# A change to a kernel

A Trainium2 kernel in raw Bass. Each change is traced through the code before it is run; then its result is given, and at the end why.

## The inputs

From the reference program:

~~~python
D_MODEL = 1024
BATCH = 1
SEQ = 1024
DEPTH = 2
GRID_W = 64
HEAD_DIM = 64
BLOCK = 128
A_HEADS = 8
A_KV = 2
B_HEADS = 8
B_KV = 2
WINDOW = 128
C_HEADS = 16
NA_ROWS = 8
NA_COLS = 16
MEM_LEN = 256
M_HEADS = 4
M_HEAD_DIM = 128
MEM_W = M_HEADS * M_HEAD_DIM
REL_BUCKETS = 32
REL_MAX_DIST = 128
ROPE_THETA = 10000.0
EPS = 1e-6
MIX_EVEN = A_HEADS * HEAD_DIM + B_HEADS * HEAD_DIM + MEM_W
MIX_ODD = C_HEADS * HEAD_DIM + MEM_W
SPLIT_EVEN = [A_HEADS * HEAD_DIM, A_KV * HEAD_DIM, A_KV * HEAD_DIM,
              B_HEADS * HEAD_DIM, B_KV * HEAD_DIM, B_KV * HEAD_DIM,
              MEM_W, MIX_EVEN]
SPLIT_ODD = [C_HEADS * HEAD_DIM, C_HEADS * HEAD_DIM, C_HEADS * HEAD_DIM,
             MEM_W, MIX_ODD]
IN_EVEN = sum(SPLIT_EVEN)
IN_ODD = sum(SPLIT_ODD)
N_EVEN = (DEPTH + 1) // 2
N_ODD = DEPTH // 2
DEPTH_2 = 1
N_MIXERS = 4
POOL_WINDOWS = (2, 4, 8, 16)
POOL_GROUP = D_MODEL // len(POOL_WINDOWS)
S5_GROUP = 16
S5_GROUPS = D_MODEL // S5_GROUP
S5_STATE = 64
def setup_inputs(seed=0):
    out = dict(first_inputs(seed))
    for name, value in second_inputs(seed + 1).items():
        if name != "x":
            out[name + "_2"] = value
    return out
def setup_inputs(seed=0):
    import zlib
    import numpy as np
    out = dict(_drawn_inputs(seed))
    spreads = {}
    factors = {'norm_gain': 5.195,
     'mem_norm_gain': 8.0,
     'q_norm_a': 8.0,
     'k_norm_a': 8.0,
     'sink_b': 8.0,
     'rel_bias': 3.097,
     'norm_mix_g_2': 4.008,
     'norm_ffn_g_2': 4.763,
     'pool_b_2': 6.988,
     'ffn_conv_b_2': 8.0}
    for name, (base, spread) in spreads.items():
        noise = np.random.default_rng([zlib.crc32(name.encode()), seed]).standard_normal(out[name].shape)
        drawn = base * np.exp(spread * noise) if base else spread * noise
        out[name] = __import__('jax').numpy.asarray(drawn.astype(out[name].dtype))
    for name, factor in factors.items():
        out[name] = (out[name] * factor).astype(out[name].dtype)
    return out
~~~

## The kernel

This version passes the check below. Parts that the changes do not touch are left out, as marked.

~~~python
import math
from contextlib import ExitStack
import numpy as np
import concourse.bass as bass
from concourse import mybir
F = mybir.dt.float32
R = mybir.dt.float32r
ALU = mybir.AluOpType
ACT = mybir.ActivationFunctionType
AX = mybir.AxisListType
S = 1024
DM = 1024
# ... lines 13 to 15 left out
HID = 2816
HT_TILES = HID // 128
C_G0, C_G1, C_MEMG, C_FING, C_MIXG, C_FFNG, C_POOLB, C_POOLS = (8 * i for i in range(8))
C_CB = 64
C_CW = C_CB + 2 * HT_TILES
NCOL = C_CW + 3 * 2 * HT_TILES
NRAW, NSPL = 3, 6
MEM_UNITS, MEM_RAW = 32, 7
B_S, B_PT, B_O, B_X = 2, 4, 6, 7
Y_BANKS, X_BANKS, Z_BANKS = ((1, 3), (5, 7)), (4, 6), (2, 0)
PLAIN = 8
GROUPS = ((0, 4), (8, 4), (16, 3))
# ... lines 28 to 33 left out
        self.sem, self.n = sem, 0
    def add(self, k=1):
        self.n += k
        return self.n
# ... lines 38 to 40 left out
    def wait_ge(self, signal, value):
        if value > self.met.get(id(signal), 0):
            self.met[id(signal)] = value
            self.e.wait_ge(signal.sem, value)
class Half:
    def __init__(self, first, tiles, n, width, bank, last, rhs, kind, to):
        self.first, self.tiles, self.n, self.width, self.bank = first, tiles, n, width, bank
        self.last, self.rhs, self.kind, self.to = last, rhs, kind, to
        self.k0 = [sum(tiles[:j]) for j in range(len(tiles))]
        self.no = self.ea = self.ed = self.va = self.vd = self.vt = self.vp = 0
class Norm:
    def __init__(self, src, n, stat, base, bank, second=None):
        self.src, self.n, self.stat, self.base, self.bank, self.second = src, n, stat, base, bank, second
        self.acc = [0, 0]
        self.var2 = self.var3 = self.rstd2 = 0
        self.sums = self.var = self.rstd = self.bcast = 0
        self.nd, self.nh, self.lo = [0] * 8, [0] * 8, [0] * 8
        self.col = self.ring = self.dst = None
        self.before = []
class Chunk:
    def __init__(self, no, layer, i, kind, j, q_slot, kv_slot, keys, wants, slots, wide, bias, sink):
        self.no, self.layer, self.i, self.kind, self.j = no, layer, i, kind, j
        self.q_slot, self.kv_slot, self.keys, self.wants = q_slot, kv_slot, keys, wants
        self.n_slots, self.cols = slots
        self.wide, self.bias, self.sink = wide, bias, sink
# ... lines 66 to 68 left out
        self.gate = [0, 0]
# ... lines 70 to 73 left out
        self.c, self.pp, self.h, self.x, self.t, self.no = c, pp, h, x, 2 * pp + x, no
# ... lines 75 to 78 left out
        self.slot = 0
# ... lines 80 to 83 left out
        both = [k for k in self.span[0] if k in self.span[1]]
# ... lines 85 to 98 left out
        self.c, self.pp, self.no, self.fin, self.yc, self.pv, self.rec = c, pp, no, fin, yc, pv, rec
# ... lines 100 to 103 left out
        self.hi, self.xb, self.lo = pa + 1, pa + 2, pp + 1
# ... lines 105 to 110 left out
        self.j, self.base, self.n, self.first, self.tiles = j, base, n, first, tiles
# ... lines 112 to 115 left out
        self.kind, self.at, self.group, self.unit, self.x = kind, at, group, unit, x
        self.g0, self.n = group if group else (0, 4)
        self.raw, self.landed, self.place = {}, {}, {}
        self.sums, self.post = {}, {}
class Product:
    def __init__(self, quad, i, no):
        self.quad, self.i, self.no = quad, i, no
        self.first = i in (0, 1, 3)
        u, x = quad.unit % 2, quad.x
        self.bank = (Y_BANKS[u][x], X_BANKS[x], Y_BANKS[u][x], Z_BANKS[x], Y_BANKS[u][x], Z_BANKS[x], Y_BANKS[u][x])[i]
        self.post = self.lo = self.before = self.ready = None
# ... lines 127 to 129 left out
        self.stored = {}
def build(nc, d):
    ctx = ExitStack()
    with ctx:
        def sb(name, shape, dt=F):
            return ctx.enter_context(nc.sbuf_tensor(name, shape, dt))
        def signal(name):
            return Signal(ctx.enter_context(nc.semaphore(name)))
        HT = sb("HT", [128, 2, 8, S], R)
        X = sb("X", [128, 8, S])
# ... lines 140 to 143 left out
        PY = sb("PY", [128, 3584])
# ... lines 145 to 148 left out
        SG = sb("SG", [128, S])
        EO = sb("EO", [128, 3200])
        ID = sb("ID", [128, 128])
        ON = sb("ON", [128, 1])
        MH = sb("MH", [128, 1])
        COL = sb("COL", [128, NCOL])
        ST = sb("ST", [128, 8, 4])
        RD = sb("RD", [128, 2, 2, 2])
        RW = sb("RW", [128, 256])
        SK = sb("SK", [128, 8])
# ... lines 159 to 164 stand in the diff
        PS = ctx.enter_context(nc.psum_tensor("PS", [128, 8, 512], F))
        RAW = [WR[:, i, :] for i in range(NRAW)] + [PY[:, 1024:1536], PY[:, 1536:2048], F1[:, :], SG[:, 0:512]]
# ... lines 167 to 172 left out
        BT = [EO[:, 768 * i:768 * i + 768] for i in range(4)]
# ... lines 174 to 180 left out
        PW = 528
# ... lines 182 to 191 stand in the diff
            return ap.bitcast(F)
        def moving(b, part, k):
            if b in (0, 1, 5):
                a = 512 if b == 5 else 0
                return HT[:, part, (0 if b == 0 else 4) + k, a:a + 512]
            o = 4096 * (2, 3, 4, 6).index(b) + 2048 * part + 512 * k
            return QKV[:, o:o + 512]
# ... lines 199 to 204 left out
        def halves(ap, h):
            return ap[:, 512 * h:512 * h + 512]
# ... lines 207 to 212 left out
        def q_at(slot, part, a=0, b=S):
            o = slot * 2048 + part * 1024
            return QKV[:, o + a:o + b]
        def k_at(slot, x, part, a=0, b=S):
# ... lines 217 to 245 left out
        d_bias, d_tab, d_out, d_mkv = (signal(n) for n in ("d_bias", "d_tab", "d_out", "d_mkv"))
        s_init = signal("s_init")
        s_whi, s_wlop, s_wlov, s_wused = (signal(n) for n in ("s_whi", "s_wlop", "s_wlov", "s_wused"))
# ... lines 249 to 252 left out
        s_sq, s_acc, s_sums, s_var, s_pow, s_bcast = (signal(n) for n in ("s_sq", "s_acc", "s_sums", "s_var", "s_pow", "s_bcast"))
        s_nd, s_nh, s_nlp, s_nlv = (signal(n) for n in ("s_nd", "s_nh", "s_nlp", "s_nlv"))
# ... lines 255 to 261 stand in the diff
        d_room = [signal(f"d_room{i}") for i in range(len(ROOM))]
        d_uroom = [signal(f"d_uroom{i}") for i in range(len(UROOM))]
        d_h = [signal(f"d_h{i}") for i in range(4)]
        d_t = [signal(f"d_t{i}") for i in range(2)]
        d_xt = [signal(f"d_xt{i}") for i in range(8)]
        steps = []
# ... lines 268 to 274 stand in the diff
            for pieces, kn, n in us:
# ... lines 276 to 306 left out
        def ahead(i):
            while at["split"] < min(i + NSPL - 1 + (4 if at["deep"] else 0), len(subs)):
                no = at["split"]
                split_place(no)
                u = subs[no][0]
# ... lines 312 to 318 stand in the diff
        def w_cols(src, k0, kn, cols):
# ... lines 320 to 357 left out
        f1, rope_end = {"after": (s_flip, 0)}, [0, 0]
# ... lines 359 to 510 left out
        def proj(name, us, kind, to, rhs, width=S, apart=False, only=None):
# ... lines 512 to 515 left out
                h = Half(first, tiles, n, w, at["bank"] % 2, n == nh - 1 or only is not None, rhs, kind, to)
# ... lines 517 to 587 left out
        def half_of(n):
            return lambda c: X[:, c, 512 * n:512 * n + 512]
# ... lines 590 to 1024 left out
        for _ in range(6):
# ... lines 1026 to 1030 left out
        for _ in closing:
            pass
        for _ in norm_split(mem_norm, C_MEMG, mem_at, MRING, [], [(d_mem[1], 16)] * 8):
            pass
# ... lines 1035 to 1041 stand in the diff
            yield
            for c in range(8):
# ... lines 1044 to 1082 left out
        def even_tail():
# ... lines 1084 to 1086 left out
            side = l1_first()
# ... lines 1088 to 1090 left out
            flush_acc()
            for _ in side:
# ... lines 1093 to 1099 stand in the diff
                yield
            yield from close(fin[n])
# ... lines 1102 to 1142 left out
            before = [(s_pp, blocks[n, 7].lo), (s_pm, s_pm.n)] + (ffn[0].lo[4:] if n == 1 else [])
            yield from norm_split(ffn[n], C_FFNG, ht_half(n), HRING, before, [(s_px, s_px.n)] * 8)
# ... lines 1145 to 1154 stand in the diff
        def turn_sums():
            for k in range(4):
# ... lines 1157 to 1172 stand in the diff
            u = pool_first[n, g] = add_units([w_cols(d["pool_w"][g], 0, 2, [(0, 256)])])[0]
            def later(c, px):
                yield
                yield
                yield
# ... lines 1178 to 1183 stand in the diff
                    c = 2 * g + o
# ... lines 1185 to 1192 left out
                        yield
# ... lines 1194 to 1205 stand in the diff
                yield
# ... lines 1207 to 1214 left out
                if n == 0:
# ... lines 1216 to 1218 left out
                    u.stored[b] = (d_h[p.buf], d_h[p.buf].add(16))
                    half_free[p.buf] = [u.stored[b]]
# ... lines 1221 to 1228 stand in the diff
                else:
                    yield
                    yield from half_pair(u, x_parts[u.i], p)
            def gen():
# ... lines 1233 to 1235 left out
                for i in range(len(p.tiles)):
# ... lines 1237 to 1243 left out
                    if i < len(p.tiles) - 1:
                        yield
# ... lines 1246 to 1252 stand in the diff
                else:
                    p.val = tail_val[n]
                defer(leave_half())
            tasks.append((f"half{j}{base}{n}", gen, 4))
        def half_pair(u, px, py):
            a, b, c = u.tiles
            X1, Y1 = halves(X[:, a, :], 0), halves(X[:, a, :], 1)
            x, y = (s_fd, px.product), (s_fd, py.product)
            for _ in pair_sums(u, (X1, HBUF[px.buf]), (Y1, HBUF[py.buf]), (X[:, b, :], d_xt[b]), (X[:, c, :], d_xt[c]), [x, y, u.fetched], tile_free[b], tile_free[c]):
                half_free[px.buf] = [u.t1, u.t3]
                yield
            tile_free[a] = [u.t1, u.t4]
            tile_free[b], tile_free[c] = [u.stored[3], u.stored[4]], [u.stored[2], u.stored[6]]
            u.stored[5] = (d_h[py.buf], d_h[py.buf].add(16))
            half_free[py.buf] = [u.t2, u.t3, u.stored[5]]
            put("u store", [HBUF[py.buf]], u.i, STORED_AT[5], d_h[py.buf], [y])
        def pair_sums(u, xs, ys, first, second, need, after1, after2):
            u.t1, u.t3 = (s_uv, s_uv.add()), (s_up, s_up.add())
            put("u sums", halves(first[0], 0), xs[1], xs[0], halves(first[0], 1), ys[1], xs[1], need + after1)
            yield
            u.t2, u.t4 = (s_uv, s_uv.add()), (s_up, s_up.add())
            put("u sums", halves(second[0], 0), ys[1], halves(first[0], 0), halves(second[0], 1), ys[0], halves(second[0], 0), after2 + [u.t1], [u.t2])
            yield
            yield
            u.stored[3] = u.stored[4] = (first[1], first[1].add(16))
            put("u store", [first[0]], u.i, 1, first[1], [u.t1, u.t3])
            yield
            u.stored[2] = u.stored[6] = (second[1], second[1].add(16))
            put("u store", [second[0]], u.i, 3, second[1], [u.t2, u.t4])
        def odd_last(first_rest, second_out):
# ... lines 1283 to 1288 left out
            for i in range(2 * PLAIN):
# ... lines 1290 to 1295 stand in the diff
        for group in GROUPS:
# ... lines 1297 to 1300 left out
        for no, p in enumerate(run):
            p.no = no
        entered = (HT_TILES - PLAIN) // 2
        wanted = [(m, which) for unit in units_of for m, which in
                  [(unit[0], A11), (unit[1], A11)] + [(unit[x], w) for x in (0, 1) for w in (A21, A22, ADD, A12)]]
        rooms, urooms, places, later = [], [], [], []
        u_wanted, u_ready, u_landed = [], {}, {}
        x_at = {}
# ... lines 1309 to 1369 left out
        def soon(t, step):
            later.append((t, step))
        def post(p):
            m, i, t = p.quad, p.i, p.no
# ... lines 1374 to 1405 stand in the diff
                then()
# ... lines 1407 to 1447 stand in the diff
                weigh(p)
            start = {}
            for g, (g0, k) in enumerate(GROUPS):
# ... lines 1451 to 1462 stand in the diff
                    p.ready = [ffn[p.i == 5].lo[k + (0 if p.i == 0 else 4)] if p.i in (0, 1, 5) else turned[p.i, k] for k in range(4)]
# ... lines 1464 to 1469 left out
                    weigh(run[t + n - 1])
# ... lines 1471 to 1508 stand in the diff
                else:
                    after_ = lambda a=after, s_=u.stored[b]: list(a) + [s_]
                put("u load", u.i, b, r, after_)
        def split_hidden(g, b, i, no):
            r, landed = u_landed[g, b, i]
            hi = (s_uh, s_uh.add())
# ... lines 1515 to 1522 stand in the diff
            for oc in range(8):
                rows_out(f"p1{oc}0", fin[0], oc, none)
            side = mixed(0)
# ... lines 1526 to 1529 left out
            other = mixed(1)
# ... lines 1531 to 1546 left out
        env0.update(last=even_last, tail=even_tail)
        env1.update(before=l1_second(), last=odd_last, tail=odd_tail)
        next(even)
        for i, _ in enumerate(first_norm()):
# ... lines 1551 to 1560 left out
        for _ in even:
# ... lines 1562 to 1567 left out
        for _ in odd:
# ... lines 1569 to 1572 left out
        for i, (u, _, _) in enumerate(subs):
# ... lines 1574 to 1585 left out
        def tensor_program(e):
# ... lines 1587 to 1601 left out
            for kind, *of in steps:
# ... lines 1603 to 1751 left out
                elif kind == "bcast":
# ... lines 1753 to 1756 left out
                    else:
                        w.wait_ge(s_pow, nm.rstd)
                    for b, o in [(nm.bank, 4)] + ([(nm.bank + 2, 12)] if both else []):
                        w.wait_ge(*until[b])
                        for t in range(nm.n // 128):
                            m = e.transpose(PS[:, b, 128 * t:128 * t + 128], nm.stat[:, o + t:o + t + 1].to_broadcast([128, 128]), ID[:, :])
                    m.then_inc(s_bcast.sem, 1)
# ... lines 1764 to 1769 stand in the diff
                    for k in (0, 1):
                        w.wait_ge(s_pp, blocks[n, 2 * g + k].lo)
                    w.wait_ge(*until[bank])
                    cols, sl = slice(128 * o, 128 * o + 128), slice(512 * n, 512 * n + 512)
                    three(PS[:, bank, :], h0[:, cols], l0[:, cols], HT[:, 0, 2 * g, sl], HT[:, 1, 2 * g, sl], True, False)
                    three(PS[:, bank, :], h1[:, cols], l1_[:, cols], HT[:, 0, 2 * g + 1, sl], HT[:, 1, 2 * g + 1, sl], False, True).then_inc(s_pm.sem, 1)
# ... lines 1776 to 1809 left out
        def scalar_program(e):
            w = Waits(e)
            def act(out, in_, func=ACT.Copy, **more):
                return e.activation(out, in_, func, **more)
# ... lines 1814 to 1820 left out
            for kind, *of in steps:
# ... lines 1822 to 1972 left out
                elif kind == "half leave":
                    p, n = of
                    ps, T = PS[:, p.bank, :], HBUF[p.buf]
                    col = p.j + (HT_TILES if p.base else 0)
# ... lines 1977 to 1979 left out
                    if n == 0:
# ... lines 1981 to 1986 stand in the diff
                    act(HBUF[p.buf], HBUF[p.buf], ACT.Silu).then_inc(s_fa.sem, 1)
                elif kind == "turn split":
                    src, b, k, base, _, _ = of
                    w.wait_ge(s_tv, base + 8)
                    act(moving(b, 0, k), src).then_inc(s_ta.sem, 1)
# ... lines 1992 to 1998 left out
                elif kind == "post":
# ... lines 2000 to 2005 left out
                    act(p.out, PS[:, p.bank, :]).then_inc(s_ga.sem, 1)
                elif kind == "centre":
# ... lines 2008 to 2014 stand in the diff
                    w.wait_ge(*need)
                    act(X[:, t, :], X[:, t, :], ACT.Silu).then_inc(s_ga.sem, 1)
                elif kind == "u split":
                    src, landed, b, k, no, _, _ = of
                    w.wait_ge(*landed)
                    w.wait_ge(s_gm, no)
                    act(moving(b, 0, k), src).then_inc(s_uh.sem, 1)
        def vector_program(e):
# ... lines 2023 to 2044 left out
            for kind, *of in steps:
# ... lines 2046 to 2277 left out
                elif kind == "block diff":
# ... lines 2279 to 2287 left out
                    e.scalar_tensor_tensor(out=X[:, c, sl], in0=X[:, c, sl], scalar=COL[:, C_FING + c:C_FING + c + 1],
                                           in1=PS[:, B_S + n, :], op0=ALU.mult, op1=ALU.mult).then_inc(s_pd.sem, 1)
                elif kind == "half conv":
                    p, n = of
                    ps, T = PS[:, p.bank, :], HBUF[p.buf]
                    col = C_CW + p.j + (HT_TILES if p.base else 0)
# ... lines 2294 to 2303 stand in the diff
                    p, n = of
                    w.wait_ge(s_fa, p.silu)
                    w.wait_ge(s_fd, p.val.freed)
                    e.tensor_tensor(HBUF[p.buf], HBUF[p.buf], HBUF[p.val.buf], ALU.mult).then_inc(s_fd.sem, 1)
                elif kind == "turn raws":
# ... lines 2309 to 2316 stand in the diff
                    e.tensor_tensor(x1, x2, x1, ALU.subtract).then_inc(s_tv.sem, 1)
                    e.tensor_tensor(x2, y2, x2, ALU.subtract).then_inc(s_tv.sem, 1)
                    w.wait_ge(s_tv, base + 6)
                    e.tensor_tensor(y2, y2, x1, ALU.subtract).then_inc(s_tv.sem, 1)
                    w.wait_ge(s_tv, base + 7)
# ... lines 2322 to 2330 stand in the diff
                        w.wait_ge(sig, value)
                    e.tensor_tensor(out, a, b, ALU.subtract).then_inc(s_uv.sem, 1)
# ... lines 2333 to 2343 left out
                elif kind == "post":
# ... lines 2345 to 2350 left out
                    e.tensor_tensor(p.out, p.out, PS[:, p.bank, :], ALU.add).then_inc(s_gd.sem, 1)
                elif kind == "taps":
# ... lines 2353 to 2366 stand in the diff
                        w.wait_ge(*hi)
                        e.tensor_tensor(moving(b, 1, k), src, f32(moving(b, 0, k)), ALU.subtract).then_inc(s_ulv.sem, 1)
                elif kind == "pool mm":
                    n, g, o, _, bank, _ = of
# ... lines 2371 to 2375 left out
        def gpsimd_program(e):
# ... lines 2377 to 2380 left out
            for kind, *of in steps:
# ... lines 2382 to 2433 left out
                elif kind == "block lo":
# ... lines 2435 to 2440 left out
                    e.tensor_tensor(HT[:, 1, b.c, sl], DSET[b.k][:, :], f32(HT[:, 0, b.c, sl]), ALU.subtract).then_inc(s_pp.sem, 1)
                elif kind == "block history":
                    b, = of
                    for sig, value in b.after:
                        w.wait_ge(sig, value)
# ... lines 2446 to 2456 stand in the diff
                        w.wait_ge(sig, value)
                    e.tensor_tensor(out, a, b, ALU.subtract).then_inc(s_up.sem, 1)
# ... lines 2459 to 2474 left out
        def sync_program(e):
# ... lines 2476 to 2483 left out
            for kind, *of in steps:
# ... lines 2485 to 2538 left out
                elif kind == "y fetch":
                    n, c, i, after, stored = of
# ... lines 2541 to 2544 left out
                elif kind == "mem back":
                    w.wait_ge(s_mm, of[0])
                    w.wait_ge(d_mkv, 32)
# ... lines 2548 to 2562 stand in the diff
                        w.wait_ge(sig, value)
                    z = src.shape[-1] // 512
                    e.dma_start(d["ud"][i, o:o + z, :, :].rearrange("b p n -> p b n"), src.rearrange("p (b n) -> p b n", n=512)).then_inc(on.sem, 16)
# ... lines 2566 to 2571 left out
                elif kind == "weight load":
# ... lines 2573 to 2583 left out
                    e.dma_start(ROOM[room][:, 0:128 * m.n].rearrange("p (k n) -> p k n", n=128), src).then_inc(d_room[room].sem, 16)
                elif kind == "u load":
                    i, b, room, after = of
                    for sig, value in after():
                        w.wait_ge(sig, value)
                    e.dma_start(UROOM[room], d["ud"][i, STORED_AT[b], :, :]).then_inc(d_uroom[room].sem, 16)
# ... lines 2590 to 2596 stand in the diff
            for n in (0, 1):
# ... lines 2598 to 2663 left out
    d["xs"] = nc.dram_tensor("xs", (8, 128, S), F, kind="Internal").ap()
# ... lines 2665 to 2668 left out
~~~

## The check

Each version is built for the chip and then run in the instruction-level simulator with its race detector on. The run must end, and the outputs must be finite and agree with the reference within bounds. A version can fail by a data race, a semaphore race, a deadlock, NaN or inf, wrong values, a read of memory that it has not written, or a refusal by the build. The simulator fills memory that was never written with NaN and refuses most reads of bytes that still belong to an earlier tile. The race detector takes semaphore waits and drains, with what follows from them, as order. Queue order serves between TensorE's matmuls and transposes, except in the row-tile case below; on another engine it does not order a compute instruction's write after an earlier compute instruction's read, whatever the distance. It also counts as data races, when nothing orders them, two engines on one PSUM bank and 32-partition quadrant, reads included; two matmuls from different row tiles of one tiling mode into one bank and quadrant; and two Pool instructions in which different Q7 cores both read or both write the same 16 partitions, the cores being counted from each operand's start partition. A wait on an engine's compute instruction covers its earlier compute instructions. Most reads of SBUF or PSUM bytes last written under another tensor's name are refused, padding included.

## Change 1, to the kernel above

~~~diff
--- before.py
+++ after.py
@@ -159,6 +159,7 @@
         PCT = sb("PCT", [128, 4, 16])
         SS = sb("SS", [128, 16])
         SM = sb("SM", [128, 16])
+        SN = sb("SN", [128, 16])
         PSB = sb("PSB", [128, 8])
         TAIL = sb("TAIL", [128, 16, 2])
         CARRY = sb("CARRY", [128, 8])
@@ -182,10 +183,13 @@
         HSET = [EO[:, 2 * PW * i:2 * PW * i + PW] for i in range(2)]
         DSET = [EO[:, 2 * PW * i + PW:2 * PW * i + PW + 512] for i in range(2)]
         HBUF = [PY[:, 1024:1536], PY[:, 1536:2048], SG[:, 0:512], SG[:, 512:1024]]
-        CV, CG, TV, TG = (0, 2), (1, 3), (4, 6), (5, 7)
+        CV, CG, TG = (0, 2), (1, 3), (5, 7)
+        VAL = [SG[:, :], PY[:, 1024:2048]]
+        OUT_AT = (4, 0, 6, 2, 1, 5, 3, 7)
         ROOM = [EO[:, 2048:2560], EO[:, 2560:3072], F1[:, :], PY[:, 3072:3584]] + [EO[:, 512 * i:512 * i + 512] for i in range(4)]
         ROOM += [PY[:, 0:512], PY[:, 512:1024], PY[:, 2048:2560]]
         UROOM = [WR[:, i, :] for i in range(NRAW)] + [PY[:, 2560:3072]] + HBUF
+        UROOM += [X[:, c, 512 * h:512 * h + 512] for c in (4, 6) for h in (0, 1)]
         TMP = [[EO[:, 512 * i:512 * i + 512] for i in range(4)],
                [PY[:, 0:512], PY[:, 512:1024], PY[:, 2048:2560], PY[:, 2560:3072]]]
         def f32(ap):
@@ -255,7 +259,7 @@
         s_yh, s_ylp, s_ylv = signal("s_yh"), signal("s_ylp"), signal("s_ylv")
         s_pd, s_pp, s_pa, s_pm, s_px, s_hist = (signal(n) for n in ("s_pd", "s_pp", "s_pa", "s_pm", "s_px", "s_hist"))
         s_fm, s_fa, s_fd = (signal(n) for n in ("s_fm", "s_fa", "s_fd"))
-        s_tv, s_ta, s_tlv, s_tlp = (signal(n) for n in ("s_tv", "s_ta", "s_tlv", "s_tlp"))
+        s_tv, s_ta, s_tlv = (signal(n) for n in ("s_tv", "s_ta", "s_tlv"))
         s_gm, s_gh, s_glv, s_glp, s_gsv, s_gsp = (signal(n) for n in ("s_gm", "s_gh", "s_glv", "s_glp", "s_gsv", "s_gsp"))
         s_ga, s_gd = signal("s_ga"), signal("s_gd")
         s_uv, s_up, s_uh, s_ulv, s_ulp = (signal(n) for n in ("s_uv", "s_up", "s_uh", "s_ulv", "s_ulp"))
@@ -268,7 +272,7 @@
         def put(*step):
             steps.append(step)
         units, subs, half_lo, used = [], [], [], {}
-        at = {"load": 0, "split": 0, "both": 0, "bank": 0, "ys": 0, "slot": 0, "task": 0, "gen": None, "piece": 0, "rope": False, "f1": False, "one": False, "deep": None}
+        at = {"load": 0, "split": 0, "both": 0, "bank": 0, "ys": 0, "slot": 0, "task": 0, "gen": None, "piece": 0, "rope": False, "f1": False, "one": False, "deep": None, "second": None}
         raw_at = []
         def add_units(us):
             first, tiles = len(subs), []
@@ -312,7 +316,10 @@
                 while at["load"] <= min(u + (MEM_RAW if at["load"] < MEM_UNITS else NRAW) - 1, len(units) - 1):
                     load_next()
                 s_whi.add()
-                on = s_wlov if no < at["both"] and no % (2 if no < 2 * MEM_UNITS else 3) else s_wlop
+                if no < at["both"]:
+                    on = s_wlov if no % (2 if no < 2 * MEM_UNITS else 3) else s_wlop
+                else:
+                    on = s_wlov if at["second"] and no >= at["second"] and no % 4 == 3 else s_wlop
                 half_lo.append((on, on.add()))
                 put("split", no)
                 at["split"] += 1
@@ -1035,7 +1042,7 @@
         x_norm = [Norm(half_of(n), 512, SS, 512 * n, B_S + n) for n in (0, 1)]
         l1 = [Norm(half_of(n), 512, SS, 512 * n, B_S + n) for n in (0, 1)]
         fin = [Norm(half_of(n), 512, SS, 512 * n, B_S + n, C_FING) for n in (0, 1)]
-        ffn = [Norm(half_of(n), 512, SM, 512 * n, B_S + n) for n in (0, 1)]
+        ffn = [Norm(half_of(n), 512, (SN, SM)[n], 512 * n, B_S + n) for n in (0, 1)]
         h_norms = [x_norm, l1]
         def first_norm():
             yield
@@ -1093,7 +1100,7 @@
                 pass
         blocks, pool_first = {}, {}
         pool_no, squared = {}, [0, 0]
-        state = {"side": iter(()), "first": False, "kept": False}
+        state = {"side": iter(()), "first": False}
         def mixed(n):
             flush_acc()
             for _ in range(2 + 2 * n):
@@ -1145,10 +1152,8 @@
             if n == 0:
                 state["first"] = True
             else:
-                for c in range(8):
-                    tile_free[c] = [(d_xt[c], d_xt[c].add(16))]
-                    put("x spill", c)
-                state["kept"] = True
+                ffn[0].again = s_bcast.add()
+                put("bcast again", ffn[0], B_PT + 1, ffn[1])
                 yield
                 yield from turn_sums()
         turned = {}
@@ -1157,16 +1162,18 @@
                 tmp = TMP[k % 2]
                 base = s_tv.n
                 s_tv.add(8)
+                ffn[0].raws = base + 4
+                for c in (k, k + 4):
+                    tile_free[c] = [kept[c], (s_nd, ffn[1].nd[7]), (s_tv, base + 4)]
                 free = [turned[b, k - 2] for b in (2, 3, 4, 6)] if k > 1 else ffn[1].lo + [(s_sums, s_sums.n), (s_acc, s_acc.n), (s_pp, blocks[1, 7].lo), (s_mm, state["mm"])]
                 put("turn raws", k, tmp, base, free)
                 yield
                 yield
                 put("turn sums", tmp, base)
                 yield
-                for z, (b, i) in enumerate(((2, 3), (3, 0), (4, 1), (6, 2))):
-                    on = s_tlp if z % 2 else s_tlv
+                for b, i in ((2, 3), (3, 0), (4, 1), (6, 2)):
                     hi = (s_ta, s_ta.add())
-                    turned[b, k] = (on, on.add())
+                    turned[b, k] = (s_tlv, s_tlv.add())
                     put("turn split", tmp[i], b, k, base, hi, turned[b, k])
                     yield
         def pool_task(n, g):
@@ -1178,6 +1185,10 @@
                 yield
                 square(ffn[n], c, px)
                 squared[n] += 1
+                if n == 1:
+                    yield
+                    kept[c] = (d_xt[c], d_xt[c].add(16))
+                    put("x spill", c, px)
             def gen():
                 ahead(u)
                 for o in range(2):
@@ -1194,12 +1205,12 @@
             tasks.append((f"pool{n}{g}", gen, 2))
         half_free, half_no, tail_val = [[]] * 4, [0], {}
         hidden = [Hidden(i) for i in range(11)]
-        x_parts, tile_free = {}, {}
+        x_parts, tile_free, kept = {}, {}, {}
         def half_task(j, base, n):
             p = Ffn(j, base, n, *add_units(in_units(d["ffn_in"], [(base + 128 * j, 128)])))
             def leave_half():
                 yield
-                p.freed = s_fd.add(2 if n == 0 else 4)
+                p.freed = s_fd.add(2)
                 put("half conv", p, n)
                 if base == 0:
                     return
@@ -1221,8 +1232,7 @@
                     put("u store", [HBUF[p.buf]], u.i, STORED_AT[b], d_h[p.buf], [(s_fd, p.product)])
                 elif j % 2 == 0:
                     x_parts[u.i] = p
-                    assert state["kept"]
-                    u.tiles = ((4, 5, 6), (7, 1, 3))[u.i % 2]
+                    u.tiles = ((0, 4, 1), (5, 2, 6))[u.i % 2]
                     a = u.tiles[0]
                     u.fetched = (d_xt[a], d_xt[a].add(32))
                     put("u fetch", u.i, a, list(tile_free[a]) + [u.stored[0], u.stored[1]])
@@ -1246,7 +1256,7 @@
                 p.at = 2 * j + (base > 0)
                 p.after = [(s_sums, fin[1].sums), sg_after[1]] + half_free[p.buf]
                 half_free[p.buf] = None
-                p.left = s_fa.add(2 if n == 0 else 1)
+                p.left = s_fa.add(2 if n == 0 else 4)
                 put("half leave", p, n)
                 if base == 0:
                     tail_val[n] = p
@@ -1290,6 +1300,7 @@
                 half_task(i // 2, HID * (i % 2), 0)
                 if i in (4, 6, 8, 9):
                     pool_task(1, (4, 6, 8, 9).index(i))
+            at["second"] = len(subs)
             for i in range(2 * PLAIN):
                 half_task(i // 2, HID * (i % 2), 1)
         units_of = [[Quad("in", PLAIN + 2 * u + x, None, u, x) for x in (0, 1)] for u in range((HT_TILES - PLAIN) // 2)]
@@ -1374,32 +1385,49 @@
             if m.kind == "in":
                 cv, cg = X[:, CV[m.x], :], X[:, CG[m.x], :]
                 p.out = halves(*((cv, 0), (cv, 0), (cv, 1), (cg, 1), (cg, 1), (cv, 1), (cg, 0))[i])
-                p.by = s_gd if i in (1, 4, 5) else s_ga
-                p.after = [m.post[{1: 0, 4: 3, 5: 2}[i]]] if p.by is s_gd else list(x_at.get((CV if i in (0, 2) else CG)[m.x], ()))
+                free = x_at.get((CV if i in (0, 2) else CG)[m.x], ())
             else:
                 f, h = ((m.at, 0), (m.at, 0), (m.at, 1), (m.at + 1, 1), (m.at + 1, 1), (m.at, 1), (m.at + 1, 0))[i]
-                p.out, p.by, p.after = halves(X[:, f, :], h), s_gd, [x_at[f, h]]
+                p.out = halves(X[:, OUT_AT[f], :], h)
+                free = x_at[OUT_AT[f]]
+            if m.kind == "in" or m.group is GROUPS[0]:
+                p.by = s_gd if i in (1, 4, 5) else s_ga
+                p.after = [m.post[{1: 0, 4: 3, 5: 2}[i]]] if p.by is s_gd else list(free)
+            else:
+                p.by, p.after = s_gd, [sum_at[f, h]]
             p.post = m.post[i] = (p.by, p.by.add())
             put("post", p)
             if m.kind == "out":
-                x_at[f, h] = p.post
-                if m.group is GROUPS[-1] and i in (1, 4, 5, 6):
-                    d_out.add(16)
-                    soon(t + 2, lambda: put("out", f, h, p.post))
+                sum_at[f, h] = p.post
+                if m.group is GROUPS[-1]:
+                    if i != 6:
+                        add_x(m, i)
+                    if i in (1, 4, 5, 6):
+                        d_out.add(16)
+                        soon(t + 2, lambda: put("out", f, h, sum_at[f, h]))
             elif i == 5:
-                centre(m, CV[m.x], TV[m.x], m.at, [m.post[1], m.post[5]], t + 2, lambda: x_at.__setitem__(CV[m.x], [m.val]))
+                centre(m, CV[m.x], "value", m.at, [m.post[1], m.post[5]], t + 2, lambda: x_at.__setitem__(CV[m.x], [m.val]))
             elif i == 6:
-                centre(m, CG[m.x], TG[m.x], HT_TILES + m.at, [m.post[4], m.post[6]], t + 3, lambda: gate_done(m, t + 4))
-        def centre(m, c, t, col, need, at_, then):
+                centre(m, CG[m.x], "gate", HT_TILES + m.at, [m.post[4], m.post[6]], t + 3, lambda: gate_done(m, t + 4))
+        def add_x(m, i):
+            for f, h in {0: [(m.at, 0)], 2: [(m.at, 1)], 3: [(m.at + 1, 1)], 5: [(m.at + 1, 0)]}.get(i, ()):
+                r, landed = u_landed["x", f, h]
+                after = [landed] + ([sum_at[f, h]] if (f, h) in sum_at else [])
+                sum_at[f, h] = (s_gd, s_gd.add())
+                put("x add", halves(X[:, OUT_AT[f], :], h), UROOM[r], after)
+                urooms.append((r, [sum_at[f, h]]))
+                fetch_hidden()
+        def centre(m, c, to, col, need, at_, then):
+            t, key = (VAL[m.x], to + str(m.x)) if to == "value" else (X[:, TG[m.x], :], TG[m.x])
             def go():
                 mid = (s_ga, s_ga.add())
-                put("centre", m, c, t, col, need + list(x_at.get(t, ())), )
+                put("centre", m, c, t, col, need + list(x_at.get(key, ())))
                 soon(at_ + 1, lambda: taps(mid))
             def taps(mid):
                 at1 = s_gd.add()
                 done_ = (s_gd, s_gd.add())
                 put("taps", m, c, t, col, at1, mid)
-                if c == CV[m.x]:
+                if to == "value":
                     m.val = done_
                 else:
                     m.gate = done_
@@ -1407,41 +1435,39 @@
             soon(at_, go)
         def gate_done(m, at_):
             x_at[CG[m.x]] = [m.gate]
-            tv, tg = TV[m.x], TG[m.x]
+            tg = TG[m.x]
             def silu():
                 m.silu = (s_ga, s_ga.add())
                 put("silu", tg, m.gate)
             def gated():
                 m.u = (s_gd, s_gd.add())
-                put("gated", tg, tv, m.silu, m.val)
-                x_at[tv] = [m.u]
+                put("gated", tg, VAL[m.x], m.silu, m.val)
+                x_at["value" + str(m.x)] = [m.u]
                 u = hidden[m.at // 2]
                 if m.x == 0:
                     soon(at_ + 4, lambda: first_part(u))
                 else:
-                    for z, _ in enumerate(pair(u)):
-                        pass
+                    pair(u)
             def first_part(u):
                 u.stored[0] = (d_xt[tg], d_xt[tg].add(16))
                 put("u store", [halves(X[:, tg, :], 0)], u.i, STORED_AT[0], d_xt[tg], [m.u])
             def pair(u):
                 other = units_of[m.unit][0]
                 xs, ys = X[:, TG[0], :], X[:, TG[1], :]
-                steps_ = pair_sums(u, (halves(xs, 0), halves(xs, 1)), (halves(ys, 0), halves(ys, 1)), (SG[:, :], d_t[0]), (PY[:, 1024:2048], d_t[1]),
-                                   [other.u, m.u], *t_after)
+                steps_ = pair_sums(u, (halves(xs, 0), halves(xs, 1)), (halves(ys, 0), halves(ys, 1)), (VAL[0], d_t[0]), (VAL[1], d_t[1]),
+                                   [other.u, m.u], [], [])
                 def go(z):
                     if next(steps_, "end") == "end":
-                        t_after[:] = [[u.stored[3]], [u.stored[2]]]
+                        x_at["value0"], x_at["value1"] = [u.stored[3]], [u.stored[2]]
                         x_at[TG[0]] = [u.t1, u.t3, u.stored[0]]
                         u.stored[1] = u.stored[5] = (d_xt[tg], d_xt[tg].add(16))
                         put("u store", [X[:, tg, :]], u.i, STORED_AT[1], d_xt[tg], [m.u])
                         x_at[tg] = [u.t2, u.t3, u.t4, u.stored[5]]
                 for z in range(5):
                     soon(at_ + 3 + z, lambda z=z: go(z))
-                yield
             soon(at_ + 1, silu)
             soon(at_ + 2, gated)
-        t_after = [[], []]
+        sum_at = {}
         def last_products():
             n = len(places)
             for p in run[5:n - 1]:
@@ -1451,12 +1477,15 @@
                 start[14 * (entered + 2 * g)] = g
             x_at.update((c, list(tile_free[c])) for c in range(8))
             assert state["split"] == 5
-            t_after[:] = [[v for b in half_free[2:4] for v in b], [v for b in half_free[0:2] for v in b]]
+            x_at["value0"], x_at["value1"] = ([v for b in half_free[i:i + 2] for v in b] for i in (2, 0))
             raw_last = {raw_slot(u): u for u in range(len(units))}
+            urooms[:0] = [(8 + 2 * i + h, x_at[c]) for i, c in enumerate((4, 6)) for h in (0, 1)]
             for r in range(NRAW):
                 urooms.append((r, raw_last[r]))
             for g, (g0, k) in enumerate(GROUPS):
                 u_wanted.extend((g, b, i) for b in range(7) for i in range(k))
+            for f in range(0, 8, 4):
+                u_wanted.extend(("x", f + a + b, h) for a, h in ((0, 0), (0, 1), (1, 1), (1, 0)) for b in (0, 2))
             for t, p in enumerate(run):
                 m = p.quad
                 if m.kind == "in":
@@ -1471,38 +1500,28 @@
                 while any(at_ <= t for at_, _ in later):
                     z = min(range(len(later)), key=lambda z: (later[z][0], z))
                     later.pop(z)[1]()
-                if t >= 14 * (entered - 1) - 4:
+                if t >= 14 * (entered - 1) - 8:
                     fetch_hidden()
                 for s0, g in start.items():
                     for z in range(4):
                         b, z2 = divmod(t - (s0 - 14) - 2, 2)
                         if 0 <= b < 7 and z // 2 == z2 and z < GROUPS[g][1]:
                             split_hidden(g, b, z, s0 - 14 + 2 * b + 2)
-                if t == 14 * entered + 12:
-                    for r in range(4, 8):
-                        urooms.append((r, [v for part in t_after for v in part]))
-                if 14 * entered - 4 <= t:
-                    bring_back(t)
+                if t == 14 * entered + 10:
+                    urooms.extend((r, x_at["value0"] + x_at["value1"]) for r in range(4, 8))
             post(run[-1])
             while later:
                 z = min(range(len(later)), key=lambda z: (later[z][0], z))
                 later.pop(z)[1]()
-        back = []
-        def reload_x(c):
-            after = list(x_at[c])
-            v = (d_xt[c], d_xt[c].add(16))
-            put("x reload", c, after)
-            x_at[c, 0] = x_at[c, 1] = v
-        def bring_back(t):
-            for c, due in ((0, 0), (2, 1), (1, 4), (3, 5), (4, 6), (6, 7), (5, 11), (7, 12)):
-                if t == 14 * entered + due:
-                    reload_x(c)
         def fetch_hidden():
             while urooms and u_wanted:
                 g, b, i = u_wanted.pop(0)
                 r, after = urooms.pop(0)
+                u_landed[g, b, i] = r, (d_uroom[r], d_uroom[r].add(16))
+                if g == "x":
+                    put("x part", b, i, r, list(after))
+                    continue
                 u = hidden[GROUPS[g][0] // 2 + i]
-                u_landed[g, b, i] = r, (d_uroom[r], d_uroom[r].add(16))
                 if r < NRAW and isinstance(after, int):
                     v = after
                     after_ = lambda v=v, s_=u.stored[b]: [(s_whi, unit_last[v] + 1)] + raw_done[v] + [s_]
@@ -1515,8 +1534,11 @@
             on = s_ulp if i == 3 else s_ulv
             lo = u_ready[GROUPS[g], b, i] = (on, on.add())
             put("u split", UROOM[r], landed, b, i, no, hi, lo)
-            urooms.append((r, [hi, lo]))
-            fetch_hidden()
+            if r < 8 or b < 3:
+                urooms.append((r, [hi, lo]))
+                fetch_hidden()
+            else:
+                x_at[(4, 6)[(r - 8) // 2]] = x_at.get((r - 8) // 2, []) + [hi, lo]
         def odd_tail():
             none = iter(())
             at["deep"] = (at["split"], s_pv.n)
@@ -1764,6 +1786,14 @@
                     until[nm.bank] = (s_nd, nm.nd[7]) if not both else (s_pd, blocks[nm.bank - B_S, 7].scaled)
                     if both:
                         until[nm.bank + 2] = until[nm.bank]
+                elif kind == "bcast again":
+                    nm, b, other = of
+                    w.wait_ge(s_pow, nm.rstd)
+                    w.wait_ge(*until[b])
+                    for t in range(nm.n // 128):
+                        m = e.transpose(PS[:, b, 128 * t:128 * t + 128], nm.stat[:, 4 + t:5 + t].to_broadcast([128, 128]), ID[:, :])
+                    m.then_inc(s_bcast.sem, 1)
+                    until[b] = until[other.bank] = (s_tv, nm.raws)
                 elif kind == "pool mm":
                     n, g, o, u, bank, px = of
                     (h0, l0), (h1, l1_) = weights(u), weights(u + 1)
@@ -1981,6 +2011,14 @@
                         act(TAIL[:, p.at, :], ps[:, 510:512]).then_inc(s_fa.sem, 1)
                     act(T, ps, ACT.Identity, bias=COL[:, C_CB + col:C_CB + col + 1],
                         scale=COL[:, C_CW + 4 * HT_TILES + col:C_CW + 4 * HT_TILES + col + 1]).then_inc(s_fa.sem, 1)
+                    if n == 1:
+                        w0, w1 = COL[:, C_CW + col:C_CW + col + 1], COL[:, C_CW + 2 * HT_TILES + col:C_CW + 2 * HT_TILES + col + 1]
+                        t0, t1 = TAIL[:, p.at, 0:1], TAIL[:, p.at, 1:2]
+                        w.wait_ge(s_fa, p.left - 3)
+                        act(T[:, 0:1], t1, ACT.Identity, bias=T[:, 0:1], scale=w1).then_inc(s_fa.sem, 1)
+                        act(T[:, 1:2], t1, ACT.Identity, bias=T[:, 1:2], scale=w0).then_inc(s_fa.sem, 1)
+                        w.wait_ge(s_fa, p.left - 2)
+                        act(T[:, 0:1], t0, ACT.Identity, bias=T[:, 0:1], scale=w0).then_inc(s_fa.sem, 1)
                 elif kind == "half silu":
                     p, n = of
                     w.wait_ge(s_fd, p.freed)
@@ -2008,7 +2046,7 @@
                     m, c, t, col, need = of
                     for sig, value in need:
                         w.wait_ge(sig, value)
-                    act(X[:, t, :], X[:, c, :], ACT.Identity, bias=COL[:, C_CB + col:C_CB + col + 1],
+                    act(t, X[:, c, :], ACT.Identity, bias=COL[:, C_CB + col:C_CB + col + 1],
                         scale=COL[:, C_CW + 4 * HT_TILES + col:C_CW + 4 * HT_TILES + col + 1]).then_inc(s_ga.sem, 1)
                 elif kind == "silu":
                     t, need = of
@@ -2294,10 +2332,6 @@
                     w0, w1 = COL[:, col:col + 1], COL[:, col + 2 * HT_TILES:col + 2 * HT_TILES + 1]
                     w.wait_ge(s_fa, p.left)
                     e.scalar_tensor_tensor(out=T[:, 1:512], in0=ps[:, 0:511], scalar=w1, in1=T[:, 1:512], op0=ALU.mult, op1=ALU.add).then_inc(s_fd.sem, 1)
-                    if n == 1:
-                        e.scalar_tensor_tensor(out=T[:, 0:1], in0=TAIL[:, p.at, 1:2], scalar=w1, in1=T[:, 0:1], op0=ALU.mult, op1=ALU.add).then_inc(s_fd.sem, 1)
-                        w.wait_ge(s_fd, p.freed - 2)
-                        e.scalar_tensor_tensor(out=T[:, 0:2], in0=TAIL[:, p.at, :], scalar=w0, in1=T[:, 0:2], op0=ALU.mult, op1=ALU.add).then_inc(s_fd.sem, 1)
                     w.wait_ge(s_fd, p.freed - 1)
                     e.scalar_tensor_tensor(out=T[:, 2:512], in0=ps[:, 0:510], scalar=w0, in1=T[:, 2:512], op0=ALU.mult, op1=ALU.add).then_inc(s_fd.sem, 1)
                 elif kind == "half product":
@@ -2309,8 +2343,10 @@
                     k, tmp, base, free = of
                     for sig, value in free:
                         w.wait_ge(sig, value)
-                    for i, (c, a) in enumerate(((k, 0), (k, 512), (k + 4, 0), (k + 4, 512))):
-                        e.tensor_tensor(tmp[i], f32(HT[:, 0, c, a:a + 512]), f32(HT[:, 1, c, a:a + 512]), ALU.add).then_inc(s_tv.sem, 1)
+                    w.wait_ge(s_bcast, ffn[0].again)
+                    for i, (c, n) in enumerate(((k, 0), (k, 1), (k + 4, 0), (k + 4, 1))):
+                        e.scalar_tensor_tensor(out=tmp[i], in0=X[:, c, 512 * n:512 * n + 512], scalar=COL[:, C_FFNG + c:C_FFNG + c + 1],
+                                               in1=PS[:, (B_PT + 1, ffn[1].bank)[n], :], op0=ALU.mult, op1=ALU.mult).then_inc(s_tv.sem, 1)
                 elif kind == "turn sums":
                     (x1, x2, y1, y2), base = of
                     w.wait_ge(s_tv, base + 4)
@@ -2322,9 +2358,8 @@
                     e.tensor_tensor(y1, y1, y2, ALU.subtract).then_inc(s_tv.sem, 1)
                 elif kind == "turn split":
                     src, b, k, _, hi, lo = of
-                    if lo[0] is s_tlv:
-                        w.wait_ge(*hi)
-                        e.tensor_tensor(moving(b, 1, k), src, f32(moving(b, 0, k)), ALU.subtract).then_inc(s_tlv.sem, 1)
+                    w.wait_ge(*hi)
+                    e.tensor_tensor(moving(b, 1, k), src, f32(moving(b, 0, k)), ALU.subtract).then_inc(s_tlv.sem, 1)
                 elif kind == "u sums":
                     out, a, b, _, _, _, need, *_ = of
                     for sig, value in need:
@@ -2353,14 +2388,19 @@
                     m, c, t, col, at1, centre = of
                     w0, w1 = COL[:, C_CW + col:C_CW + col + 1], COL[:, C_CW + 2 * HT_TILES + col:C_CW + 2 * HT_TILES + col + 1]
                     w.wait_ge(*centre)
-                    e.scalar_tensor_tensor(out=X[:, t, 1:S], in0=X[:, c, 0:S - 1], scalar=w1, in1=X[:, t, 1:S], op0=ALU.mult, op1=ALU.add).then_inc(s_gd.sem, 1)
+                    e.scalar_tensor_tensor(out=t[:, 1:S], in0=X[:, c, 0:S - 1], scalar=w1, in1=t[:, 1:S], op0=ALU.mult, op1=ALU.add).then_inc(s_gd.sem, 1)
                     w.wait_ge(s_gd, at1)
-                    e.scalar_tensor_tensor(out=X[:, t, 2:S], in0=X[:, c, 0:S - 2], scalar=w0, in1=X[:, t, 2:S], op0=ALU.mult, op1=ALU.add).then_inc(s_gd.sem, 1)
+                    e.scalar_tensor_tensor(out=t[:, 2:S], in0=X[:, c, 0:S - 2], scalar=w0, in1=t[:, 2:S], op0=ALU.mult, op1=ALU.add).then_inc(s_gd.sem, 1)
                 elif kind == "gated":
                     t, v, silu, val = of
                     w.wait_ge(*silu)
                     w.wait_ge(*val)
-                    e.tensor_tensor(X[:, t, :], X[:, t, :], X[:, v, :], ALU.mult).then_inc(s_gd.sem, 1)
+                    e.tensor_tensor(X[:, t, :], X[:, t, :], v, ALU.mult).then_inc(s_gd.sem, 1)
+                elif kind == "x add":
+                    out, x, after = of
+                    for sig, value in after:
+                        w.wait_ge(sig, value)
+                    e.tensor_tensor(out, out, x, ALU.add).then_inc(s_gd.sem, 1)
                 elif kind == "u split":
                     src, _, b, k, _, hi, lo = of
                     if lo[0] is s_ulv:
@@ -2446,11 +2486,6 @@
                     w.wait_ge(s_hist, 8)
                     w.wait_ge(s_pd, blocks[1, b.c - 2].diff if b.c > 1 else blocks[0, 7].diff)
                     e.tensor_copy(HSET[b.k][:, 0:16], HIST[:, b.c, :]).then_inc(s_hist.sem, 1)
-                elif kind == "turn split":
-                    src, b, k, _, hi, lo = of
-                    if lo[0] is s_tlp:
-                        w.wait_ge(*hi)
-                        e.tensor_tensor(moving(b, 1, k), src, f32(moving(b, 0, k)), ALU.subtract).then_inc(s_tlp.sem, 1)
                 elif kind == "u sums":
                     _, _, _, out, a, b, need, *more = of
                     for sig, value in need + (more[0] if more else []):
@@ -2548,15 +2583,14 @@
                     for i in (0, 1):
                         e.dma_start(QKV[:, 4096 + 2048 * i:6144 + 2048 * i].bitcast(F), d["mkv"][:, 2048 * i:2048 * i + 2048]).then_inc(d_mkv.sem, 16)
                 elif kind == "x spill":
-                    c, = of
-                    w.wait_ge(s_nd, ffn[0].nd[7])
-                    w.wait_ge(s_nd, ffn[1].nd[7])
+                    c, px = of
+                    w.wait_ge(*px)
                     e.dma_start(d["xs"][c, :, :], X[:, c, :]).then_inc(d_xt[c].sem, 16)
-                elif kind == "x reload":
-                    c, after = of
+                elif kind == "x part":
+                    f, h, room, after = of
                     for sig, value in after:
                         w.wait_ge(sig, value)
-                    e.dma_start(X[:, c, :], d["xs"][c, :, :]).then_inc(d_xt[c].sem, 16)
+                    e.dma_start(UROOM[room], d["xs"][f, :, 512 * h:512 * h + 512]).then_inc(d_uroom[room].sem, 16)
                 elif kind == "u store":
                     (src,), i, o, on, need = of
                     for sig, value in need:
@@ -2590,7 +2624,7 @@
                 elif kind == "out":
                     f, h, need = of
                     w.wait_ge(*need)
-                    e.dma_start(d["out"][128 * f:128 * f + 128, 512 * h:512 * h + 512], halves(X[:, f, :], h)).then_inc(d_out.sem, 16)
+                    e.dma_start(d["out"][128 * f:128 * f + 128, 512 * h:512 * h + 512], halves(X[:, OUT_AT[f], :], h)).then_inc(d_out.sem, 16)
             w.wait_ge(d_out, 256)
             for on in d_h + d_t + d_xt:
                 w.wait_ge(on, on.n)
~~~

### Trace

1. Hunks in order:
 - `SN` is added (64 B per partition).
 - `TV` becomes `VAL` (SG and PY 1024:2048), `OUT_AT` permutes the output chunks, and `UROOM` gains rooms 8–11 (X chunks 4 and 6).
 - `s_tlp` goes. Weight splits from `at["second"]` on put every fourth lo on `s_wlov`.
 - `ffn[0]` takes `SN`. "bcast again" writes bank 5 and keeps bank 3.
 - "turn raws" reads X and PSUM. All turn lo work is on Vector.
 - "x spill" goes out per chunk. `u.tiles` are renumbered.
 - The n=1 half boundary moves to Scalar (`s_fa` +4, `s_fd` +2).
 - Group 0 output posts overwrite. "x part" and "x add" bring the residual late, replacing reload.

2. Bank hold. Could bank 3 or 5 be rewritten while "turn raws" reads it? PE sets `until[b] = until[other.bank] = (s_tv, nm.raws)`. Engine programs follow step building, so `raws` is the last k's base+4. Later PE users wait on `until`. Between the `ffn[1]` broadcast and "bcast again" bank 3 is guarded by `nd[7]` only; the banks of half tasks are left out, so nothing is claimed there. The order of `s_bcast.add()` and put agrees.

3. "turn raws" operands: in0 is SBUF, in1 is PSUM, the scalar is a [P,1] column. The Trainium skill allows one PSUM tensor input for Vector, so the operands are legal. The value X·gain·rstd equals the former hi+lo. `ffn[0].stat` lives in SN, so ffn[1] no longer overwrites it, and the repeat waits on `(s_pow, nm.rstd)`. X is final: the broadcast follows the sums, which follow the squares of `px`.

4. Removed Pool turn split. Vector now does `w.wait_ge(*hi)` and then the subtraction for every one. Reuse of TMP at k=2 waits `turned[b, 0]`, which implies hi. The waits are complete.

5. Half boundary, n=1, with left = L. The main act gives L-3; after a wait on L-3, T[0] += w1·t1 gives L-2 and T[1] += w0·t1 gives L-1; after a wait on L-2, T[0] += w0·t0 gives L. Taps: output 0 needs w1·x[-1] + w0·x[-2], output 1 needs w0·x[-1]; they agree. TAIL was written by earlier `s_fa` acts, covered by L-3. Vector waits `p.left`, then its two ops give freed-1 and freed, matching add(2).

6. Spill and tile reuse. `kept[c]` is put once px is awaited; the earlier half of X is covered by the later increment. `tile_free` is `[kept[c], nd[7], s_tv base+4]`, so spill, norm and raws all end before a fetch overwrites X. Tiles (0,4,1) and (5,2,6) need k=0,1,2. Is `tile_free` there at the first fetch? The interleaving of the side generator with the halves is left out; turn k=0 follows the norm that n=1 halves need, so no failure shows.

7. VAL timing. For unit u, x=1, i=6 has no=14u+13; `at_`=14u+17, and the last `go` is due at 14u+24, which sets `value0` and `value1`. The next value centre for x=0 is posted from no=14u+24 and its `go` is due at 14u+26, so it sees `stored[3]`. That store waits t1 and t3 only, while t2 also reads VAL[0] half 0. Is t2 unordered with the Scalar centre? The centre's need includes `m.post[5]` on `s_gd`, a Vector instruction issued after t2 (14u+21). A wait on it covers t2. For VAL[1], `stored[2]` waits t2 and t4.

8. Rooms 4–7 join at t=14·7+10=108. Unit 6's last `go` is due at 84+24=108 and the `later` loop runs first, so both stores are in the list.

9. Rooms 8–11. `x_at[(4, 6)[(r - 8) // 2]] = x_at.get((r - 8) // 2, []) + [hi, lo]` reads key 0 or 1, which are chunks 0 and 1, not 4 and 6. So the second room of a chunk replaces the first room's pair. With s0=98 and eight rooms circulating (whether room 3 joins is left out), b=0,2,4 use 8–11; b=4 retires them at t=94,95. For chunk 4, room 9's later `s_uh` and `s_ulv` cover room 8. For chunk 6, room 11 (i=3) has lo on `s_ulp`; room 10's lo on `s_ulv` is lost.

10. Is the Scalar post into chunk 6 half 0 then a race with Vector's lo read of room 10? That post (no=99) is put at about t=100. Before it, Scalar's b=6 split at t=98 waits on its landing. That load into a recycled room waits b=5's `[hi, lo]`, with lo on `s_ulv` issued after b=4, i=2. So Scalar has already passed room 10's reader. With seven rooms the last uses are b=3 and b=4, and later loads again wait a later Vector lo. The stale key only adds old, satisfied waits, and both values are lists, so no type error.

11. Group 0 posts: i=0, 2, 3 and 6 copy on Scalar; i=1, 4, 5 add after posts 0, 3, 2. All eight (f, h) of a unit start with a copy. Chunk 0 waits m.val; chunks 1 and 3 wait gate; chunk 5 waits t1, t3, stored[0]; chunk 7 waits t2, t3, t4, stored[5], set at t=108, before unit 1 posts from 113. No stale sum is added.

12. Residual. `u_wanted` x order is (f,0), (f+2,0), (f,1), (f+2,1), then (f+1,1), (f+3,1), (f+1,0) and (f+3,0), the order `add_x` consumes at i=0,2,3,5. With s2=154, b=6 splits at 154 and 155 pull parts about seven ahead, so the first `add_x` finds `u_landed`. Each (f,h) gets one add, chained by `sum_at`; i=6 posts after its add, and "out" reads the final `sum_at`. Sixteen outs give 256. The spilled xs are complete, since each `kept` is awaited before its chunk is overwritten.

13. Weight lo on Vector at no%4==3: increment owner and `half_lo` entry use the same `on`; the consumer lines are left out. Put order gives no visible cycle.

14. Weighing: the riskiest new access is the Scalar overwrite of chunk 6 after the wrong-key lookup. It is closed by the b=6 landing wait through b=5's lo. Residual risk lies in left-out half banks and interleaving. A pass is the likelier forecast.

Verdict before the run: it passes the check (chance of passing: 73 in 100).

### Result

The version failed with a data race.

~~~text
RaceCondition: Single-core race (core 0)
WRITE(X) without proper synchronization with prior op READ(X) which is DVE instruction #2652, but this WRITE is only synchronized with DVE instructions through #2651.
Prior Instruction I-14111 : DVE TensorTensor wait:S[s_uv]>=7 out=[dt.float32@X_set+6144:[[8192, 128], [1, 512]]] in=[dt.float32@SG_set+512:[[1024, 128], [1, 512]], dt.float32@X_set+2048:[[8192, 128], [1, 512]]] op=AluOpType.subtract  update:S[s_uv]++1
Current Instruction I-7922 : ACT Activation wait:S[d_xt2]>=48 out=[dt.float32@X_set+2048:[[8192, 128], [1, 512]]] in=[dt.float32@PS_set+1536:[[4096, 128], [1, 512]], 0, 1, 0] func=ActivationFunctionType.Copy  update:S[s_ga]++1
~~~

## Trying a fix

The prior operation is Vector's second difference of plain unit 3: `s_uv>=7` is its t1, it writes chunk 6 (6144) from `SG` half 1 and reads chunk 2 half 0 (2048). The current one is Scalar's post of bank 3 (PS+1536) into chunk 2, with `d_xt2>=48`: one spill and two stores of 16. In `pair_sums`, `stored[3]` waits only `u.t1` and `u.t3`, yet t2 still reads `first`. `tile_free[b]` holds that store alone. The new `u.tiles` make b chunk 2, `CV[1]`, posted into directly, and chunk 4, now rooms 8 and 9. The release must carry `u.t2`; placed in `tile_free[b]` it serves both without delaying the store. `value0` has the same omission, covered only through `post[5]`. The room 8-11 release also drops a reader by reading key 0 or 1.

~~~diff
--- before.py
+++ after.py
@@ -1273,5 +1273,5 @@
                 yield
             tile_free[a] = [u.t1, u.t4]
-            tile_free[b], tile_free[c] = [u.stored[3], u.stored[4]], [u.stored[2], u.stored[6]]
+            tile_free[b], tile_free[c] = [u.t2, u.stored[3], u.stored[4]], [u.stored[2], u.stored[6]]
             u.stored[5] = (d_h[py.buf], d_h[py.buf].add(16))
             half_free[py.buf] = [u.t2, u.t3, u.stored[5]]
@@ -1459,5 +1459,5 @@
                 def go(z):
                     if next(steps_, "end") == "end":
-                        x_at["value0"], x_at["value1"] = [u.stored[3]], [u.stored[2]]
+                        x_at["value0"], x_at["value1"] = [u.t2, u.stored[3]], [u.stored[2]]
                         x_at[TG[0]] = [u.t1, u.t3, u.stored[0]]
                         u.stored[1] = u.stored[5] = (d_xt[tg], d_xt[tg].add(16))
@@ -1539,5 +1539,6 @@
                 fetch_hidden()
             else:
-                x_at[(4, 6)[(r - 8) // 2]] = x_at.get((r - 8) // 2, []) + [hi, lo]
+                c = (4, 6)[(r - 8) // 2]
+                x_at[c] = x_at[c] + [hi, lo]
         def odd_tail():
             none = iter(())
~~~

Scalar's post into chunk 2 and the loads into rooms 8 and 9 now wait for t2 as well as the store, so the reported pair is ordered. Every added wait names an instruction put earlier, no increment count changes and no space is added, so a deadlock is unlikely. The main risk is another race that this one hid, in the left-out orderings of banks, halves or rooms; that keeps the chance moderate. Chance of passing: 72 in 100.

The patched version passed the check.

The run confirms the missing wait on `u.t2`; the patched version was not run on a chip. The patch cures the fault and gives up no part of the change. The `value0` and `x_at[c]` hunks were not tested alone, so neither is proven necessary. "covered only through `post[5]`" is too narrow: loads into rooms 4 to 7 also wait for `stored[2]`, whose store waits for t2. No further place to mend shows.

## Why change 1 failed

The rule that decides the case comes from the check and the message: a write needs order after an earlier read, and a store's semaphore proves, of compute instructions, only those that were ordered before the store was issued. The Trainium skill calls unsynchronised access by two engines to the same memory a real hazard, so a chip could subtract the wrong data.

Before the change, tiles (4,5,6) and (7,1,3) kept chunk 2 out. Chunk 5 was first overwritten by the gate `centre`, which waits for `m.post[4]`, a later Vector instruction. Chunk 1, half 0, was first overwritten at i=6, likely after the value `centre` had waited for `m.post[5]`.

The trace in hindsight. Step 6 is where it went wrong. It checked `tile_free` only as `[kept[c], nd[7], s_tv base+4]`, the guard before the first fetch, and never read the line in `half_pair` that replaces it. Step 11 examined the output posts but not the "in" posts, whose `free = x_at.get((CV if i in (0, 2) else CG)[m.x], ())` takes that list.

Step 7 asked the right question, that t2 also reads the first buffer while its store waits t1 and t3 only. It asked it for `VAL[0]` alone and closed it by `m.post[5]`. The first post into chunk 2 has no such wait, and `CV` = (0, 2) beside `(5, 2, 6)` showed that.

Steps 9 and 10 named the wrong `x_at` key. The patched version corrects it with `x_at[c] = x_at[c] + [hi, lo]`; whether it could race was not run, the message being another pair. Step 14 then took the overwrite of chunk 6 for the riskiest access and put the remaining risk in lines left out, while the faulty list stood in printed code.

To carry over. When a change renumbers the buffers of a shared routine, list every reader of each buffer and check that its free list, or another wait before the next write, covers each one. A store's completion covers, of compute instructions, only those that the waits and drains of its issuing engine up to the issue covered, with the earlier ones of the same engines, not a later reader of the same bytes.
